# A change to a kernel

A Trainium2 kernel in raw Bass. Each change is traced through the code before it is run; then its result is given, and at the end why.

## The inputs

From the reference program:

~~~python
D_MODEL = 1024
BATCH = 1
SEQ = 1024
DEPTH = 1
MEM_LEN = 256
EXPAND = 2
D_MIX = EXPAND * D_MODEL
GLA_HEADS = 4
GLA_HEAD_K = 128
GLA_HEAD_V = 256
GLA_KEY_WIDTH = GLA_HEADS * GLA_HEAD_K
GLA_VAL_WIDTH = GLA_HEADS * GLA_HEAD_V
GLA_LOWRANK = 16
GLA_GATE_TAU = 16.0
HGRN_HEADS = 4
HGRN_HEAD_DIM = 128
HGRN_WIDTH = HGRN_HEADS * HGRN_HEAD_DIM
LB_FLOOR = 1e-30
XATTN_HEADS = 4
XATTN_HEAD_DIM = 128
XATTN_WIDTH = XATTN_HEADS * XATTN_HEAD_DIM
SPLIT_SIZES = (GLA_KEY_WIDTH, GLA_KEY_WIDTH, GLA_VAL_WIDTH, GLA_LOWRANK,
               HGRN_WIDTH, HGRN_WIDTH, HGRN_WIDTH,
               XATTN_WIDTH,
               D_MIX)
D_IN_PROJ = 6160
CHUNK = 16
NORM_EPS = 1e-6
GRID_W = 64
CTX_LEN = 256
N_MIXERS = 2
N_CONV_LAYERS = (DEPTH + N_MIXERS - 1) // N_MIXERS
N_DELTA_LAYERS = DEPTH // N_MIXERS
CONV_WIDTH = 31
DN_HEADS = 8
DN_HEAD_DIM = D_MODEL // DN_HEADS
DN_SHORT_CONV = 5
DN_CHUNK = 64
N_DIRS = 2
DN_QKV = 3 * D_MODEL
FFN_HIDDEN = 4 * D_MODEL
EPS = 1e-6
def setup_inputs(seed=0):
    out = dict(first_inputs(seed))
    for name, value in second_inputs(seed + 1).items():
        if name != "x":
            out[name + "_2"] = value
    return out
def setup_inputs(seed=0):
    import zlib
    import numpy as np
    out = dict(_drawn_inputs(seed))
    spreads = {}
    factors = {'gla_b_gate': 3.319,
     'norm1_g_2': 8.0,
     'norm2_g_2': 17.492,
     'final_g_2': 19.491,
     'conv_b_pw1_2': 8.0,
     'conv_b_dw_2': 8.0,
     'conv_ln_g_2': 23.051,
     'conv_ln_b_2': 23.63,
     'conv_b_pw2_2': 40.894}
    for name, (base, spread) in spreads.items():
        noise = np.random.default_rng([zlib.crc32(name.encode()), seed]).standard_normal(out[name].shape)
        drawn = base * np.exp(spread * noise) if base else spread * noise
        out[name] = __import__('jax').numpy.asarray(drawn.astype(out[name].dtype))
    for name, factor in factors.items():
        out[name] = (out[name] * factor).astype(out[name].dtype)
    return out
~~~

## The kernel

This version passes the check below. Parts that the changes do not touch are left out, as marked.

~~~python
from collections import Counter
from contextlib import ExitStack
import numpy as np
import concourse.bass as bass
from concourse import mybir
F32 = mybir.dt.float32
F32R = mybir.dt.float32r
U8 = mybir.dt.uint8
ALU = mybir.AluOpType
ACT = mybir.ActivationFunctionType
AXX = mybir.AxisListType.X
T = 1024
# ... lines 13 to 28 left out
NM_ = 5
# ... lines 30 to 41 left out
MOD_LATE = 5.0
NMOD = 5
TURN = 2.5
# ... lines 45 to 56 left out
def unit_plan():
    plan = [("glr",)]
    for h in range(4):
        plan += [("gq", h), ("gk", h), ("gv", h, 0), ("gv", h, 1)]
        if h == 0:
            plan += [("mk", i) for i in range(4)] + [("mv", i) for i in range(4)]
# ... lines 63 to 71 stand in the diff
    for h in range(2):
        for f in range(8):
            plan += [("pa", f, h), ("pg", f, h)]
    mlp = [[], []]
    for h in range(2):
        mlp[h] += [("w1", i, h) for i in range(GT)]
        for g in range(AHEAD_GROUPS):
            if g + 1 < AHEAD_GROUPS:
                mlp[h] += [("w1", (g + 1) * GT + i, h) for i in range(GT)]
            elif h:
# ... lines 82 to 107 left out
class Plan:
    def __init__(self):
        self.order, self.nth, self.kinds = [], {}, Counter()
# ... lines 111 to 113 left out
    def piece(self, kind, *a):
        for eng in ("dve", "pool"):
            model = "sq_add3" if kind == "sq_add" and a[0] == 3 else kind
            if model in COST[eng]:
                self.now[eng] = max(self.now[eng], 0 if kind in ("tap", "ptap") else self.now["pe"]) + COST[eng][model]
        self.kinds[kind] += 1
        self.nth[(kind,) + a] = self.kinds[kind]
        self.order.append((kind,) + a)
# ... lines 122 to 126 left out
def make_plan():
    P = Plan()
    piece, take = P.piece, P.take
    G, S, O = Ring([0, 1, 2]), Ring([3, 4]), Ring([6, 7])
    n_units = len(UNITS)
    loaded, split, ended = [4], [0], P.ended
    at_unit, put, window = [0], [], [3]
    now = P.now
    lanes = {"dve": [], "pool": []}
    ahead, pace = [AHEAD], [PASS]
    def u_split():
        q = split[0]
        while loaded[0] <= q:
# ... lines 140 to 146 left out
    def u_advance(j):
        while loaded[0] < min(n_units, j + NW) and loaded[0] - NW in ended:
            u_load()
        while split[0] < min(n_units, j + window[0], loaded[0]):
            u_split()
    def u_get(*kind):
        while put:
            ended[put.pop()] = ("put_back",)
        while is_ahead(UNITS[at_unit[0]]):
# ... lines 156 to 169 left out
    def later(us, work):
        due.append((now["pe"] + us, work))
        due.sort(key=lambda d: d[0])
    def after(us, *a):
        later(us, lambda: piece(*a))
    def next_due():
        due.pop(0)[1]()
    credit, rate, turn = [0.0, 0.0], [0.5, 0.0], [0]
    def tick(us):
        while due and now["pe"] >= due[0][0]:
            next_due()
        credit[0] += rate[0] * us
        while credit[0] >= 1.0 and (bg or bg2):
# ... lines 183 to 186 left out
        while credit[1] >= 1.0 and bg3:
            credit[1] -= step_in(bg3)
        now["pe"] += us
        for lane in lanes:
            while lanes[lane] and now[lane] < now["pe"] + ahead[0]:
# ... lines 192 to 212 left out
    def mixed_up_to(n):
        while len(bg) > n:
            step_in(bg)
    def crossed_up_to(n):
        while len(bg3) > n:
            step_in(bg3)
    def drain(upto=0):
        while bg3 and (bg or bg2):
# ... lines 221 to 223 left out
        while len(bg) > upto:
            step()
        while bg2 and not upto:
# ... lines 227 to 236 left out
    def project(kind, out, n, before=None):
# ... lines 238 to 307 left out
    while not R_done[0] or len(bg2) > 1:
# ... lines 309 to 314 left out
    def finish_later(n, hh):
        started[n >= 8, hh] += 1
        def rms():
            piece("rms", n, hh)
            later(LATER[1], scale)
        def scale():
            piece("scale", n, hh)
            later(LATER[2], turn)
        tiles = 2 if n < 4 else 1
        def turn():
            while P.kinds["turn_o"] - P.kinds["ot_store"] > 4 - tiles:
                next_due()
# ... lines 327 to 330 left out
            later(LATER[3], store)
# ... lines 332 to 334 left out
        later(LATER[0], rms)
    def osb_ready(n, hh):
        while fin_n[n >= 8, hh] < started[n >= 8, hh]:
            next_due()
        while n == 8 and fin_n[False, 1] < 4:
            if due:
                next_due()
            else:
                step_in(bg)
    def linear(n):
# ... lines 345 to 357 left out
        assert ("v_out", n if n < 4 else 4 + (n - 4) // 2, 3) in P.nth
# ... lines 359 to 398 left out
    def memory():
        while bg2:
# ... lines 401 to 445 left out
    def recurrent(n):
# ... lines 447 to 449 left out
        after(FORGET[0], "forget_sig", n, 1)
        def forget():
            piece("forget", n)
            later(FORGET[2], lambda: bg.append(linear(n)))
        later(FORGET[0] + FORGET[1], forget)
    recurrent(4)
    values(4, "hi", 0)
# ... lines 457 to 459 left out
    recurrent(6)
    values(5, "hi", 1)
    recurrent(7)
    rate[0], rate[1] = RATE[2], CROSS[1]
    queries(2)
# ... lines 465 to 471 stand in the diff
            gate_unit[e] = u_get("gate", e)
        name = ("mix", e, h)
        take(ring[0], *name)
        gemm("proj", gate_unit[e], (name,), 8)
        if h:
            u_done(gate_unit[e], "mix", e, 1)
    def mix_out(e, h, first=True):
# ... lines 479 to 486 stand in the diff
            mix_out(e, h)
    mod = {"n": 0, "done": None}
    def mod_sum(least=1):
        if mod["done"] is None:
            return
# ... lines 492 to 498 left out
    def mods(n):
        mod_sum()
        for i in range(mod["n"], min(96, mod["n"] + n)):
            piece("mod", i)
            if i + NMOD < 96:
                after(MOD_LATE, "mod_load", i + NMOD)
            if i % 8 == 7:
                mod_sum(0)
                mod["done"] = (i // 8, 0)
        mod["n"] = min(96, mod["n"] + n)
# ... lines 509 to 513 left out
    def add_sq(which, f, h):
# ... lines 515 to 520 left out
        P.square[which, f, h] = (i, sq["last"].get(i))
        sq["last"][i] = (which, f, h)
        piece("sq", which, f, h)
        if which == 3 and f < 7:
            after(2.5, "sq_add", which, f, h)
        elif not is_last_square(which, f):
# ... lines 527 to 552 left out
                    out_done(out, g, f, h, last)
                if h:
                    u_done(j, out, g, 2 * j2 + 1, 1)
            if h == 0:
                between()
    rate[0] = RATE[3]
# ... lines 559 to 582 stand in the diff
    P.before_mod = max((n for n in P.use if P.use[n][0] == 5), key=lambda n: P.use[n][1])
    for i in range(NMOD):
# ... lines 585 to 600 stand in the diff
    S = O
    def modulated(which, h):
        for k in range(8):
            piece(which + "_mul", h, k)
            if k:
                piece(which + "_lo", h, k - 1)
            piece(which + "_hi", h, k)
# ... lines 608 to 622 left out
    for g in range(NG):
        if g < NG - 1:
            for j2 in range(4):
                out_pair("wo", "wo_out", g, j2, None)
                mods(NMOD)
        else:
            mods(96)
            mod_sum(0)
            piece("w1_col")
# ... lines 632 to 639 stand in the diff
    B = Ring([0, 1, 2, 3])
    up_free = [True] * 10
    pace[0], window[0] = 0.2275, NW
    co_done, hurry = {}, [False]
    rate[0] = 1.0
    def conv_dve(f, h):
# ... lines 646 to 666 left out
    def together(kinds, names):
        js = [u_get(*kind) for kind in kinds]
# ... lines 669 to 684 left out
    def means(h):
        take(S, "mean", h)
        left = list(range(8))
        while left:
# ... lines 689 to 695 left out
    def until(us):
        while now["pe"] < us and not hurry[0]:
# ... lines 698 to 730 left out
    for h in range(2):
        for f in range(8):
            while not up_free[(8 * h + f) % 10]:
# ... lines 734 to 755 left out
    def beside(work, taps):
        for n, _ in enumerate(work):
# ... lines 758 to 761 left out
    while not all((f, 0) in co_done for f in range(8)):
        lanes_step()
    hurry[0] = True
    while bg:
# ... lines 766 to 837 left out
    while not all((f, 1) in co_done for f in range(8)):
# ... lines 839 to 877 left out
    for b, name in P.before_conv.items():
        P.after_conv |= {n for n in P.use if P.use[n] == (b, P.use[name][1] + 1)}
    return P
# ... lines 881 to 889 left out
    def wait_ge(self, sem, count):
        if self.seen.get(id(sem), 0) < count:
            self.eng.wait_ge(sem, count)
            self.seen[id(sem)] = count
def build_program(nc, wall, wmod, xT, memT, vecs, gup, ident_d, masks_d, out, oscr, parts):
    es = ExitStack()
    with es:
# ... lines 897 to 899 left out
        def at(name, cols, dt, off):
            assert off + cols * size[dt] <= END, (name, off + cols * size[dt] - END)
            return nc.alloc_sbuf_tensor_at(name, [128, cols], dt, offset=off)
# ... lines 903 to 906 left out
        P = make_plan()
        nth, use, ended = P.nth, P.use, P.ended
        sig = Signals(nc, es)
# ... lines 910 to 912 left out
        K4 = 4096
        hb0 = base[0]
        HB = take("HB", 2 * 8 * T, F32R)
        WH = take("WH", NW * 1024, F32R)
        wl0 = base[0]
        WL = take("WL", NW * 1024, F32R)
        RAW = at("RAW", NW * 1024, F32, wl0)
# ... lines 920 to 925 left out
        res0 = base[0]
# ... lines 927 to 937 left out
        def cut(x, h):
            return x[:, h * 512:(h + 1) * 512]
# ... lines 940 to 958 left out
        xsq = [at(f"p0sq{i}", 1024, F32, x0 + i * K4) for i in (1, 2, 4, 5)]
        xacc = at("p0acc", 1024, F32, x0 + 3 * K4)
        dg0 = at("p0dg", 1024, F32, x0 + 4 * K4)
        macc, mdg = (at(f"mem{i}", 256, F32, x0 + 8 * K4 + i * 1024) for i in range(2))
        msq, mtm = ([at(f"mem{n}{i}", 256, F32, o + i * 1024) for i in range(2)]
                    for n, o in (("sq", x0 + 6 * K4), ("tm", x0 + 8 * K4 + 2048)))
        mraw = at("mraw", 8 * 256, F32, x0 + 9 * K4)
        mhl = [at("mhi", 8 * 256, F32R, x0 + 11 * K4), at("mlo", 8 * 256, F32R, x0 + 15 * K4)]
        mst = at("mst", 448, F32, x0 + 17 * K4)
        gupt = at("gupt", 512, F32, x0 + 17 * K4 + 2048)
        XQ = [at("XQ0", 1024, F32, x0 + 8 * K4), at("XQ1", 1024, F32, x0 + 16 * K4 + 2048)]
        o = x0 + K4
        KT_ = at("KT", 1024, F32, o)
        VB = [at(f"VB{i}", 2048, F32, o + (1 + 2 * i) * K4) for i in range(2)]
        ST = at("ST", 768, F32, o + 5 * K4)
        GLR = at("GLR", 1024, F32, o + 6 * K4)
        DUMP = at("DUMP", 256, F32, x0 + 18 * K4)
# ... lines 976 to 978 left out
        MK = at("MK", 1024, F32, o + 4 * K4)
        MV = at("MV", 1024, F32, o + 5 * K4)
        PP = at("PP", 768, F32, o + 6 * K4)
        PT = at("PT", 512, F32, o + 6 * K4 + 3072)
        sets = [[at(f"set{i}{n}", 1024, F32, res0 + (3 * i + a) * K4) for a, n in enumerate("qkg")] for i in range(2)]
        TB = at("TB", 1024, F32, res0 + 6 * K4)
        AB = at("AB", 1024, F32, res0 + 7 * K4)
# ... lines 986 to 993 left out
        def sums_of(n):
            return (R1, R2) if n >= 8 else (SS, RS)
        def decay(n, l, hh):
            if l == 0:
                return half(sets[n % 2][2], hh)
# ... lines 999 to 1006 stand in the diff
        MRAW = at("MODRAW", NMOD * 512, F32, xo + 14 * K4 + 4096)
        ACC = {1: at("ACC1", 1024, F32, xo + 2 * K4), 2: at("ACC2", 1024, F32, xo + 3 * K4)}
        SQ = {1: [at(f"SQP{i}", 512, F32, xo + i * 2048) for i in range(4)]}
        SQ[2] = SQ[1]
        DG = at("DG", 1024, F32, xo + 14 * K4)
        TM = [at(f"TM{i}", 512, F32, xo + 6 * K4 + i * 2048) for i in range(4)]
# ... lines 1013 to 1015 left out
        CO = [[at(f"CO{f}", 512, F32, x0 + (2 + f) * K2) for f in range(8)],
              [at(f"COB{f}", 512, F32, x0 + 18 * K2 + (8 + f) % 10 * UPW * 4 if f not in BY_POOL[1] else
                  x0 + 21 * K2 + 10 * UPW * 4 if f == BY_POOL[1][0] else hb0 + (8 + f) * K4 + K2) for f in range(8)]]
        YT = [[at(f"YT{h}{i}", 512, F32, (x0 + (10 + i) * K2, hb0 + (4 + i) * K4 + K2)[h]) for i in range(4)] for h in range(2)]
        LNDG = [at(f"LNDG{h}", 512, F32, (x0 + 14 * K2, hb0 + 3 * K4 + K2)[h]) for h in range(2)]
# ... lines 1021 to 1023 left out
        PR = [at(f"PR{i}", 512, F32, o) for i, o in enumerate((x0 + 18 * K2 + 10 * UPW * 4, x0 + 19 * K2 + 10 * UPW * 4,
                                                              x0 + 15 * K2, hb0 + K2, hb0 + K4 + K2,
# ... lines 1026 to 1032 left out
        def acc_of(which, h):
            return BANKS[use["acc3", h][0]] if which == 3 else cut(ACC[which], h)
# ... lines 1035 to 1042 left out
        FIN = [at(f"FIN{i}", 1024, F32, hb0 + i * K4) for i in range(8)]
# ... lines 1044 to 1048 left out
        for q, u in enumerate(UNITS):
            kind = "parts" if is_split(u) else "raw"
            at_slot[kind, q % NW] += 1
            (parts_n if is_split(u) else raw_n)[q] = at_slot[kind, q % NW]
        back_n = {q: 1 + sum(is_ahead(UNITS[p]) for p in range(q % NW, q, NW)) for q, u in enumerate(UNITS) if is_ahead(u)}
        back_of = {u[1:]: q for q, u in enumerate(UNITS) if is_ahead(u)}
        def generation(j):
            return {"pa": 1, "pg": 1, "pw2": 2, "w1": 3}.get(UNITS[j][0], 0)
        ot_n = {}
# ... lines 1058 to 1063 stand in the diff
        fin_n = {p[1:]: i for i, p in enumerate(p for p in P.order if p[0] == "rms")}
        def wait_full(w, *name):
            b, i = use[name]
            w.wait_ge(full[b], i)
        def wait_taken(w, *name):
            b, i = use[name]
            w.wait_ge(taken[b], i)
        def wait_unit_read(w, q):
# ... lines 1072 to 1074 left out
            elif name[0] == "mv_end" and name[1] < 3:
# ... lines 1076 to 1081 left out
        def pe_program(pe):
            w = Waits(pe)
            def start(name, first=True):
# ... lines 1085 to 1087 left out
                if name in P.after_conv:
                    w.wait_ge(sig["taps_end"], P.kinds["taps_end"])
# ... lines 1090 to 1110 left out
            def proj(j, k, nk, names):
                hi, lo = weights(j)
                ks = slice(k * 128, k * 128 + 128)
                gen = generation(j)
                for n, (a, part) in enumerate(((hi, 0), (hi, 1), (lo, 0))):
# ... lines 1116 to 1145 left out
            def mk(h, k, j):
                bank, done = start(("mk_out", h), k == 0)
                hi, lo = weights(j)
                w.wait_ge(sig["m_lo"], k + 1)
                for n, (a, part) in enumerate(((hi, 0), (hi, 1), (lo, 0))):
# ... lines 1151 to 1156 left out
            def mv(k, m, j):
                bank, done = start(("mv_out", m), k == 0)
                hi, lo = weights(j)
                w.wait_ge(sig["m_lo"], k + 1)
                for n, (part, b) in enumerate(((0, hi), (1, hi), (0, lo))):
# ... lines 1162 to 1167 left out
                elif k % 2 and m:
                    i.then_inc(sig["mv_unit"], 1)
            def values(v, hf, tl, k, j):
                bank, done = start(("v_out", v, hf), tl == 0 and k == 0)
                hi, lo = weights(j)
                t = 2 * hf + tl
                for n, (part, b) in enumerate(((0, hi), (1, hi), (0, lo))):
# ... lines 1175 to 1268 left out
            def pairs(j, k, f, names, rhs, wait_rhs):
                hi, lo = weights(j)
                ks = slice(k * 256 + f % 2 * 128, k * 256 + f % 2 * 128 + 128)
                for n, (a, part) in enumerate(((hi, 0), (hi, 1), (lo, 0))):
# ... lines 1273 to 1281 left out
            def wo(j, k, nk, names, g, f):
                e = 4 * g + k
                def wait_mix(part, h):
                    w.wait_ge(sig["mix_lo" if part else "mix_hi"], nth["mix", e, h])
                pairs(j, k, f, names, lambda part, h: cut(MX[e % NM_][part], h), wait_mix)
# ... lines 1287 to 1313 left out
            def all_sums(which, h):
# ... lines 1315 to 1321 left out
                for n, src in enumerate((acc, SQ[which][P.square[which, 7, h][0]][:, :])):
# ... lines 1323 to 1336 left out
            def n1_row(h):
                row(("n1_row", h), cut(DG, h), "n1_row")
            def n3_row(h):
                row(("n3_row", h), DG3[h][:, :], "n3_row")
            def n4_row(h):
                row(("n4_row", h), cut(DG4, h), "n4_row")
# ... lines 1343 to 1359 left out
            work = dict(proj=proj, x_sum=x_sum, x_row=x_row, m_sum=m_sum, m_row=m_row, mk=mk, mv=mv, values=values,
                        gate_up=gate_up, diag=diag, level=level, turn_k=turn_k, chunk=chunk, turn_o=turn_o,
                        x_score=x_score, x_turn=x_turn, x_value=x_value, wo=wo, w2=w2, mod_sum=mod_sum, n1_sum=n1_sum,
# ... lines 1363 to 1367 left out
            for kind, *a in P.order:
                if kind in work:
                    work[kind](*a)
        def wait_out_product(w):
            wait_full(w, "wo_out", 3, 7, 1)
            w.wait_ge(sig["mix_m"], nth["mix", 15, 1])
            w.wait_ge(sig["mix_lo"], nth["mix", 15, 1])
# ... lines 1375 to 1380 left out
        def wait_conv_over(w):
            w.wait_ge(sig["taps_end"], P.kinds["taps_end"])
            w.wait_ge(sig["ptap"], P.kinds["ptap"])
# ... lines 1384 to 1390 left out
        def set_free(w, n):
            if n < 2:
                wait_x_done(w)
            elif n < 8:
                wait_full(w, "o", n - 2, 7)
            elif n < 10:
# ... lines 1397 to 1413 left out
        osq_n = {p[1:]: i + 1 for i, p in enumerate(p for p in P.order if p[0] in ("chunk", "x_value"))}
        added, add_n, n = {}, {}, 0
        for p in P.order:
# ... lines 1417 to 1420 left out
        pool_taps = [p[1:] for p in P.order if p[0] == "ptap"]
        product_of, had = [], {}
        for n, (f, h, k) in enumerate(pool_taps):
# ... lines 1424 to 1427 left out
        def square_ready(w, which, f, h):
            if which < 3:
                wait_taken(w, "wo_out", 3, f, h)
                w.wait_ge(sig["mix_m"], nth["mix", 15, 1])
                w.wait_ge(sig["mix_lo"], nth["mix", 15, 1])
            elif which == 3:
# ... lines 1434 to 1441 left out
        def act_program(ac):
# ... lines 1443 to 1459 left out
            def x_row(h):
                b, i = use["x_row", h]
                wait_full(w, "x_row", h)
                copy(cut(R, h), BANKS[b]).then_inc(taken[b], 1)
# ... lines 1464 to 1482 left out
            def mv_out(m):
                b, i = use["mv_out", m]
                wait_full(w, "mv_out", m)
                copy(cut(MV, m), BANKS[b]).then_inc(taken[b], 1)
            def gate_up(h, hf):
# ... lines 1488 to 1490 left out
                ac.activation(cut(sets[h % 2][2], hf), BANKS[b], ACT.Abs, bias=vcol("b_gate", h)).then_inc(sig["gate_abs"], 1)
# ... lines 1492 to 1571 left out
            def silu_c():
                ac.activation(sc, vcols("c", 8), ACT.Silu).then_inc(sig["silu_c"], 1)
            def mod_load(i):
                if i < NMOD:
                    wait_mixers_done(w)
                else:
# ... lines 1578 to 1584 stand in the diff
                if e >= NM_:
                    wait_full(w, "wo_out", (e - NM_) // 4, 7, 1)
                elif e >= 2:
                    wait_mixers_done(w)
                elif e:
                    wait_full(w, "x_score", 10, 7)
                copy(cut(MX[m][0], h), cut(ga, h)).then_inc(sig["mix_hi"], 1)
# ... lines 1592 to 1600 left out
            def sq(which, f, h):
                square_ready(w, which, f, h)
                i, before = P.square[which, f, h]
                if before is not None and is_last_square(*before[:2]):
                    wait_full(w, f"n{before[0]}_sum", before[2])
                elif before is not None:
# ... lines 1607 to 1609 left out
            def m1_hi(h, k):
# ... lines 1611 to 1614 left out
                wait_full(w, "mix", 15, 1)
# ... lines 1616 to 1627 left out
            def glu(f, h):
# ... lines 1629 to 1631 left out
                if n < 2:
                    w.wait_ge(sig["mix_m"], nth["mix", 15, 1])
# ... lines 1634 to 1704 left out
            work = dict(x_hi_lo=x_hi_lo, split=split, x_square=x_square, x_row=x_row, m_square=m_square, m_tile=m_tile,
                        mk_out=mk_out, mv_out=mv_out, gate_up=gate_up, gate_log=gate_log, gate_exp=gate_exp, v_out=v_out,
                        bounds=bounds, forget_sig=forget_sig, turn_k=turn_k, chunk=chunk, turn_o=turn_o, x_score=x_score,
                        x_turn=x_turn, x_value=x_value, silu_c=silu_c, mod_load=mod_load, mix=mix, sq_first=sq_first, sq=sq, m1_hi=m1_hi,
# ... lines 1709 to 1713 left out
            for kind, *a in P.order:
                if kind in work:
                    work[kind](*a)
        def dve_program(dv):
            w = Waits(dv)
            def tt(o, a, b, op):
                return dv.tensor_tensor(o, a, b, op)
# ... lines 1721 to 1728 left out
            def x_hi_lo(k):
                w.wait_ge(sig["x_hi"], k + 1)
                w.wait_ge(sig[f"d_x{k}"], 16)
                stt(hb(1, k), xr[k], vcol("norm_w", k), hb(0, k).bitcast(F32), ALU.mult, ALU.subtract).then_inc(sig["x_lo"], 1)
            def x_square(k):
                w.wait_ge(sig["d_vec"], 16)
                if k:
# ... lines 1736 to 1738 left out
                    tt(xacc[:, :], xacc[:, :], xsq[(k - 1) % 4][:, :], ALU.add).then_inc(sig["x_add"], 1)
# ... lines 1740 to 1745 left out
            def x_diag():
                w.wait_ge(sig["d_ident"], 16)
                w.wait_ge(sig["x_pow"], 1)
                tt(*spread_of(dg0[:, :], xr_r, 8), ALU.mult).then_inc(sig["x_diag"], 1)
            def m_square():
                for k in range(1, 8):
# ... lines 1752 to 1754 left out
                    tt(macc[:, :], macc[:, :], msq[k % 2][:, :], ALU.add).then_inc(sig["m_add"], 1)
            def m_sum():
                mean_plus_eps(mr, ("m_sum",), slice(0, 2), D)
            def m_diag():
                w.wait_ge(sig["m_pow"], 1)
                tt(*spread_of(mdg[:, :], mr, 2), ALU.mult).then_inc(sig["m_diag"], 1)
            def m_tile(k):
# ... lines 1762 to 1770 left out
                tt(mhl[1][:, ks], tm, mhl[0][:, ks].bitcast(F32), ALU.subtract).then_inc(sig["m_lo"], 1)
            def glr(h):
# ... lines 1773 to 1776 left out
                tt(cut(GLR[0:16, :], h), BANKS[b][0:16, :], cut(R[0:16, :], h), ALU.mult).then_inc(taken[b], 1)
            def scaled(name, n, hf, which, scale):
# ... lines 1779 to 1782 left out
                o = cut(XQ[n % 2] if n >= 8 else sets[n % 2][which], hf)
                if scale == 1.0:
                    tt(o, BANKS[b], cut(R, hf), ALU.mult).then_inc(taken[b], 1)
                else:
                    stt(o, BANKS[b], scale, cut(R, hf), ALU.mult, ALU.mult).then_inc(taken[b], 1)
# ... lines 1788 to 1797 left out
            def gate_sub(h, hf):
                b, i = use["gate_up", h, hf]
                g = cut(sets[h % 2][2], hf)
                w.wait_ge(sig["gate_min"], 2 * h + hf + 1)
                w.wait_ge(sig["gate_ln"], h + 1)
                tt(g, BANKS[b], g, ALU.subtract).then_inc(taken[b], 1)
            def bounds():
                lb_ = vcols("lb", 4)
                tt(ex, lb_, lb_, ALU.subtract).then_inc(sig["lb0"], 1)
# ... lines 1807 to 1809 left out
                tt(pr, pr, ex, ALU.mult).then_inc(sig["lb"], 1)
                w.wait_ge(sig["lb"], 2)
                tt(ex, pr, pr, ALU.subtract).then_inc(sig["lb"], 1)
# ... lines 1813 to 1822 left out
            def diag(n, hh):
# ... lines 1824 to 1830 left out
                tt(half(q, hh), half(q, hh), half(g, hh), ALU.mult).then_inc(sig["diag_q"], 1)
                tt(half(AB, hh).rearrange("p (c n) -> p c n", c=4), BANKS[b].rearrange("p (c n) -> p c n", c=4),
                   ident[:, :].unsqueeze(1).to_broadcast([128, 4, 128]), ALU.mult).then_inc(taken[b], 1)
            def level(n, l, hh):
# ... lines 1835 to 1848 left out
                tt(qv, qv, d[:, :, 0:1].to_broadcast([128, nb, H]), ALU.mult)
                tt(kv, kv, d[:, :, 1:2].to_broadcast([128, nb, H]), ALU.mult).then_inc(sig["level_k"], 1)
                tt(decay(n, l + 1, hh).unsqueeze(2), d[:, :, 0:1], d[:, :, 1:2], ALU.mult).then_inc(sig["level_t"], 1)
# ... lines 1852 to 1884 left out
            def x_score(n, t):
                b, i = use["x_score", n, t]
                wait_full(w, "x_score", n, t)
                if n > 8:
                    wait_taken(w, "x_score", n - 1, t)
                dv.tensor_reduce(NM[:, t:t + 1], BANKS[b][:, 0:256], AXX, ALU.min).then_inc(sig["x_min"], 1)
                wait_taken(w, "x_score", n, t)
# ... lines 1892 to 1908 stand in the diff
                w.wait_ge(sig[f"d_mod{i % NMOD}"], 16 * (i // NMOD + 1))
                if i:
                    w.wait_ge(sig["mod"], i)
                if k == 0:
                    w.wait_ge(sig["silu_c"], 1)
                    if c == 0:
                        wait_taken(w, *P.before_mod)
                    ts(acc, src, sc[:, 0:1], None, ALU.mult).then_inc(sig["mod"], 1)
                elif k < 7:
# ... lines 1918 to 1924 left out
            def mod_sum(c):
# ... lines 1926 to 1928 left out
                tt(modcol[:, cs], BANKS[b][:, 0:4], vcols("b_mod", 48)[:, cs], ALU.add).then_inc(taken[b], 1)
            def wo_out(g, f, h):
# ... lines 1931 to 1936 left out
                tt(rh(f, h), rh(f, h), BANKS[b], ALU.add).then_inc(taken[b], 1)
            def sq_add(which, f, h):
                i, before = P.square[which, f, h]
# ... lines 1940 to 1944 left out
                if leaves_psum(which, f):
                    if h:
                        wait_full(w, "n3_sum", 0)
                    tt(ACC[3][:, :], acc, SQ[which][i][:, :], ALU.add).then_inc(taken[use["acc3", h][0]], 1)
                else:
                    tt(acc, acc, SQ[which][i][:, :], ALU.add).then_inc(sig["sq_add"], 1)
            def w1_col():
# ... lines 1952 to 1954 left out
                tt(A1, A1, vcols("n1", 8), ALU.mult).then_inc(sig["w1_col"], 1)
                w.wait_ge(sig["w1_col"], 2)
                tt(W1, A1, vcols("fin_w", 8), ALU.mult).then_inc(sig["w1_col"], 1)
            def n1_sum(h):
                mean_plus_eps(hs(R1, h), ("n1_sum", h), slice(4 * h, 4 * h + 4), D)
                w.wait_ge(sig["n1_pow"], 2 * h + 1)
                tt(hs(RR, h), hs(R1, h), hs(R1, h), ALU.mult).then_inc(sig["n1_rr"], 1)
# ... lines 1962 to 1964 left out
                tt(hs(R2, h), hs(RR, h), BANKS[b][:, 4 * h:4 * h + 4], ALU.mult).then_inc(taken[b], 1)
# ... lines 1966 to 1968 left out
                tt(hs(RR, h), hs(R1, h), hs(R2, h), ALU.mult).then_inc(sig["n1_rr"], 1)
            def n1_row(h):
# ... lines 1971 to 1973 left out
                tt(*spread_of(cut(DG, h), hs(RR, h), 4), ALU.mult).then_inc(sig["n1_row"], 1)
# ... lines 1975 to 1986 left out
            def m1_lo(h, k):
                w.wait_ge(sig["m1_hi"], nth["m1_hi", h, k])
                stt(hb(1, k, h), TM[(8 * h + k) % 4][:, :], modcol[:, k:k + 1], hb(0, k, h).bitcast(F32), ALU.add,
                    ALU.subtract).then_inc(sig["m1_lo"], 1)
# ... lines 1991 to 1997 left out
            def m2_lo(h, k):
                w.wait_ge(sig["m2_hi"], nth["m2_hi", h, k])
                stt(hb(1, k, h), TN[h][k % 2][:, :], modcol[:, 24 + k:25 + k], hb(0, k, h).bitcast(F32), ALU.add,
                    ALU.subtract).then_inc(sig["m2_lo"], 1)
# ... lines 2002 to 2012 left out
            def tap_(f, h, k):
# ... lines 2014 to 2017 left out
                if k < 2:
                    if n <= 2:
                        wait_taken(w, *P.before_conv[4 + k])
                        w.wait_ge(sig["mod"], 96)
                    elif k == 0:
# ... lines 2023 to 2039 left out
            def taps_end(f, h):
                co = CO[h][f][:, :]
                w.wait_ge(sig["tap"], nth["tap", f, h, TAPS - 1])
                tt(co, co, BANKS[5], ALU.add).then_inc(sig["taps_end"], 1)
            def r1_dg(h):
# ... lines 2045 to 2048 left out
                tt(*spread_of(DGR[:, :], hs(R1, h), 4), ALU.mult).then_inc(sig["r1_dg"], 1)
# ... lines 2050 to 2064 left out
            def ln_r(h):
# ... lines 2066 to 2073 left out
                tt(*spread_of(LNDG[h][:, :], hs(RV, h), 4), ALU.mult).then_inc(sig["ln_r"], 1)
            def z_mul(h, f):
# ... lines 2076 to 2079 left out
                tt(c, c, BANKS[b], ALU.mult).then_inc(taken[b] if f == 7 else sig["z_mul"], 1)
            def z_lo(h, f):
                w.wait_ge(sig["z_hi"], nth["z_hi", h, f])
                wait_product(w, h)
                tt(hb(1, f, h), CO[h][f][:, :], hb(0, f, h).bitcast(F32), ALU.subtract).then_inc(sig["z_lo"], 1)
            def gbv():
                wait_mod(w, 4, 5)
                tt(GBV, modcol[:, 16:24], vcols("b_pw2", 8), ALU.mult).then_inc(sig["gbv"], 1)
            def a2():
# ... lines 2089 to 2091 left out
                tt(A2, A2, vcols("n2", 8), ALU.mult).then_inc(sig["a2"], 1)
# ... lines 2093 to 2100 left out
            def n3_row(h):
                w.wait_ge(sig["n3_pow"], h + 1)
                w.wait_ge(sig["z_lo"], 8 * h + 8)
                tt(*spread_of(DG3[h][:, :], hs(R3, h), 4), ALU.mult).then_inc(sig["n3_row"], 1)
            def hid_lo(i, h):
# ... lines 2106 to 2110 left out
                tt(HID[i % NH][1][h][:, :], BANKS[b], HID[i % NH][0][h][:, :].bitcast(F32), ALU.subtract).then_inc(taken[b], 1)
# ... lines 2112 to 2122 left out
            def n4_row(h):
                w.wait_ge(sig["n4_pow"], h + 1)
                wait_full(w, "hid", 4 * HG - 1, 1)
                tt(*spread_of(cut(DG4, h), hs(R4, h), 4), ALU.mult).then_inc(sig["n4_row"], 1)
# ... lines 2127 to 2132 left out
            work = dict(x_hi_lo=x_hi_lo, x_square=x_square, mask=mask, x_sum=x_sum, x_diag=x_diag, m_square=m_square,
                        m_sum=m_sum, m_diag=m_diag, m_tile=m_tile, glr=glr, q_out=q_out, k_out=k_out, f_out=f_out,
                        gate_up=gate_up, gate_sub=gate_sub, bounds=bounds, forget=forget, diag=diag, level=level,
                        chunk=chunk, rms=rms, scale=scale, x_score=x_score, mix_r=mix_r, mix=mix, mod=mod, mod_sum=mod_sum,
# ... lines 2137 to 2141 left out
            for kind, *a in P.order:
                if kind in work:
                    work[kind](*a)
        def pool_program(po):
            w = Waits(po)
            def root(o, made):
                n = o.shape[1]
                po.tensor_tensor(o, o, mhalf[:, 0:n], ALU.pow).then_inc(sig[made], 1)
            def split(q):
                raw, hi, lo = RAW[:, slot(q)], WH[:, slot(q)], WL[:, slot(q)]
# ... lines 2152 to 2155 left out
                po.tensor_tensor(lo, raw, hi.bitcast(F32), ALU.subtract).then_inc(sig[f"w_lo{q % NW}"], 1)
# ... lines 2157 to 2160 left out
                wait_taken(w, "m_sum")
                root(mr, "m_pow")
            def rms(n, hh):
                w.wait_ge(sig["rms"], nth["rms", n, hh])
                root(hs(sums_of(n)[1], hh), "rms_pow")
# ... lines 2166 to 2172 stand in the diff
                w.wait_ge(sig["n1_b"], h + 1)
                root(hs(R2, h), "n1_pow")
            def pads(late):
                wait_out_product(w)
                if late:
                    wait_full(w, "n1_row", 1)
                for up in (UP[8:] if late else UP[:8]):
                    po.memset(seg(up[:, :])[:, :, 0:PAD], 0.0)
                    i = po.memset(seg(up[:, :])[:, :, PAD + SEG:SEGP], 0.0)
                i.then_inc(sig["pads"], 1)
            def ptap(f, h, k):
# ... lines 2184 to 2190 left out
                po.tensor_tensor(co, co, product_of[n][0][:, :], ALU.add).then_inc(sig["ptap"], 1)
# ... lines 2192 to 2200 left out
            work = dict(split=split, x_sum=x_sum, m_sum=m_sum, rms=rms, mix=mix,
                        n1_sum=n1_sum, pads=pads, ptap=ptap, ln_r=ln_r, n3_sum=n3_sum, n4_sum=n4_sum)
            po.memset(ones[:, :], 1.0).then_inc(sig["ones"], 1)
            po.memset(mhalf, -0.5).then_inc(sig["mhalf"], 1)
            w.wait_ge(sig["mhalf"], 1)
            for kind, *a in P.order:
                if kind in work:
                    work[kind](*a)
        def sp_program(sp):
            w = Waits(sp)
            def load_x(k):
                sp.dma_start(xr[k], xT[:, k, :]).then_inc(sig[f"d_x{k}"], 16)
            def load(q):
                if q >= NW:
                    wait_unit_read(w, q - NW)
                if is_split(UNITS[q]):
# ... lines 2217 to 2220 left out
                    sp.dma_start(WH[:, slot(q)].bitcast(F32), parts[n, 0, :, :]).then_inc(sig[f"d_hi{q % NW}"], 16)
                    sp.dma_start(WL[:, slot(q)].bitcast(F32), parts[n, 1, :, :]).then_inc(sig[f"d_lo{q % NW}"], 16)
                else:
                    sp.dma_start(RAW[:, slot(q)], wall[WALL.index(contents(UNITS[q])), :, :]).then_inc(sig[f"d_raw{q % NW}"], 16)
            def put_back(q):
                n = AHEAD_UNITS.index(contents(UNITS[q]))
                w.wait_ge(sig[f"w_hi{q % NW}"], raw_n[q])
                sp.dma_start(parts[n, 0, :, :], WH[:, slot(q)].bitcast(F32)).then_inc(sig[f"d_back{q % NW}"], 16)
                w.wait_ge(sig[f"w_lo{q % NW}"], raw_n[q])
                sp.dma_start(parts[n, 1, :, :], WL[:, slot(q)].bitcast(F32)).then_inc(sig[f"d_back{q % NW}"], 16)
            def ot_store(n, hh, f):
                m = ot_n[n, hh, f]
                e = 2 * n + f if n < 4 else 4 + n
                wait_taken(w, "turn_o", n, hh, f)
                sp.dma_start(oscr[e, :, hh * 512:(hh + 1) * 512], OT[m % 4][:, :]).then_inc(sig[f"d_ot{m % 4}"], 16)
            def oi_load(e):
# ... lines 2237 to 2247 stand in the diff
                    wait_taken(w, "n4_row", h)
                else:
                    w.wait_ge(sig["final"], 7 * h + k + 1)
                sp.dma_start(out[k * 128:(k + 1) * 128, h * 512:(h + 1) * 512], rh(k, h)).then_inc(sig["d_out"], 16)
            work = dict(load=load, put_back=put_back, ot_store=ot_store, oi_load=oi_load, res_load=res_load, final=final)
            load_x(0)
            sp.dma_start(vec[:, 0:8], vecs[:, 0:8]).then_inc(sig["d_nw"], 16)
# ... lines 2255 to 2258 left out
            sp.dma_start(vec[:, 8:NV], vecs[:, 8:NV]).then_inc(sig["d_vec"], 16)
            sp.dma_start(ident[:, :], ident_d).then_inc(sig["d_ident"], 16)
            load(2)
            sp.dma_start(mraw[:, :], memT).then_inc(sig["d_mem"], 16)
            sp.dma_start(mst[:, :], masks_d).then_inc(sig["d_mask"], 16)
            sp.dma_start(gupt[0:16, :], gup).then_inc(sig["d_gup"], 16)
            load(3)
            for kind, *a in P.order:
# ... lines 2267 to 2285 left out
def lay_out(inputs):
# ... lines 2287 to 2291 left out
    at = 0
    for n, c in (("gq", 512), ("gk", 512), ("gv", 1024), ("glr", 16), ("hq", 512), ("hf", 512), ("hi", 512),
                 ("xq", 512), ("gate", 2048)):
# ... lines 2295 to 2299 left out
    for i, u in enumerate(WALL):
# ... lines 2301 to 2303 left out
        elif n == "mv":
            t = cols(kv, 512, 512, 2 * u[1], 2)
        elif n == "glr":
            wall[i].reshape(128, 8, 128)[:, :, 0:16] = cols(w_in, OFF["glr"], 16)
            continue
        elif n in ("gv", "hi"):
            t = cols(w_in, OFF[n] + u[1] * 256, 256, 4 * u[2], 4)
        elif n in OFF:
            t = cols(w_in, OFF[n] + u[1] * 128, 128)
        elif n == "wo":
            t = cols(w_out, u[2] * 256, 256, 4 * u[1], 4)
        elif n == "pa":
            t = cols(pw1, u[1] * 128, 128)
        elif n == "pg":
            t = cols(pw1, 1024 + u[1] * 128, 128)
        elif n == "pw2":
            t = cols(pw2, u[1] * 128, 128)
        elif n == "w1":
            t = cols(w1, u[1] * 128, 128)
        elif n == "w2":
# ... lines 2324 to 2348 left out
def kernel(**inputs):
# ... lines 2350 to 2355 left out
    oscr = nc.dram_tensor("oscr", (16, 128, T), F32, kind="Internal").ap()
    parts = nc.dram_tensor("parts", (len(AHEAD_UNITS), 2, 128, 1024), F32, kind="Internal").ap()
    build_program(nc, *aps, out, oscr, parts)
    r = run_bass_kernel_spmd(nc, [arrays], core_ids=[0])
    return np.ascontiguousarray(r.results[0]["outT"].T)[None]
~~~

## The check

Each version is built for the chip and then run in the instruction-level simulator with its race detector on. The run must end, and the outputs must be finite and agree with the reference within bounds. A version can fail by a data race, a semaphore race, a deadlock, NaN or inf, wrong values, a read of memory that it has not written, or a refusal by the build. The simulator fills memory that was never written with NaN and refuses most reads of bytes that still belong to an earlier tile.

## Change 1, to the kernel above

~~~diff
--- before.py
+++ after.py
@@ -63,9 +63,9 @@
     plan += [("hq", 0), ("hf", 0), ("hi", 0, 0), ("hi", 0, 1), ("xq", 0), ("hq", 1), ("hf", 1), ("xq", 1)]
     plan += [("hq", 2), ("hf", 2), ("hi", 1, 0), ("hi", 1, 1), ("hq", 3), ("hf", 3), ("xq", 2), ("xq", 3)]
     ahead = [("ahead", kind, f) for f in range(8) for kind in ("pa", "pg")]
-    stage = [("gate", e) for e in range(5)]
+    stage = [("gate", e) for e in range(6)]
     for g in range(NG):
-        stage += [("wo", g, j) for j in range(4)] + [("gate", e) for e in range(4 * g + 5, min(4 * g + 9, 16))]
+        stage += [("wo", g, j) for j in range(4)] + [("gate", e) for e in range(4 * g + 6, min(4 * g + 10, 16))]
     for n, u in enumerate(stage):
         plan += [u] + (ahead[n // 2:n // 2 + 1] if n % 2 == 0 and n // 2 < 15 else [ahead[15]] if n == 1 else [])
     assert all(u in plan for u in ahead)
@@ -465,7 +465,7 @@
     queries(3)
     ring, gate_unit = [G], {}
     def oi_load(e):
-        if e < 16:
+        if 4 <= e < 16:
             piece("oi_load", e)
     def gate_product(e, h):
         if h == 0:
@@ -479,8 +479,10 @@
         if first:
             piece("mix_r", e, h)
         piece("mix", e, h)
-        if h and e + 2 < 16:
-            after(MOD_LATE, "oi_load", e + 2)
+        if h and e >= 4:
+            later(MOD_LATE, lambda: oi_load(e + 2))
+        elif h and e < 2:
+            later(MOD_LATE, lambda: oi_load(e + 4))
     def mixed(e):
         for h in range(2):
             gate_product(e, h)
@@ -559,24 +561,22 @@
     for h in range(2):
         gate_product(0, h)
     mixed_up_to(0)
-    oi_load(0)
-    oi_load(1)
+    for i in range(4):
+        piece("oi_load", i)
     gate_product(1, 0)
     for e, h in ((0, 0), (0, 1), (1, 0)):
         piece("mix_r", e, h)
     gate_product(1, 1)
     piece("mix_r", 1, 1)
-    for h in range(2):
-        gate_product(2, h)
+    for e, h in ((2, 0), (2, 1), (3, 0)):
+        gate_product(e, h)
+        piece("mix_r", e, h)
     crossed_up_to(0)
     piece("silu_c")
-    for n, (e, h) in enumerate(((0, 0), (0, 1), (1, 0), (1, 1))):
-        later(TURN * n, lambda e=e, h=h: mix_out(e, h, False))
-    later(3 * TURN, lambda: piece("mix_r", 2, 0))
-    gate_product(3, 0)
-    while P.kinds["mix_r"] < 5:
-        next_due()
+    for n in range(8):
+        later(TURN * n, lambda n=n: mix_out(n // 2, n % 2, False))
     gate_product(3, 1)
+    piece("mix_r", 3, 1)
     drain()
     while sum(fin_n.values()) < sum(started.values()) or P.kinds["ot_store"] < P.kinds["turn_o"] or P.kinds["mix"] < 4:
         next_due()
@@ -585,16 +585,18 @@
         piece("mod_load", i)
     for f in range(8):
         after(4.0 * f, "res_load", f)
-    piece("mix_r", 2, 1)
     for h in range(2):
-        mix_out(2, h, False)
-    piece("mix_r", 3, 0)
-    gate_product(4, 0)
-    for h in range(2):
-        mix_out(3, h, h > 0)
-    mix_out(4, 0)
-    gate_product(4, 1)
-    mix_out(4, 1)
+        gate_product(4, h)
+        piece("mix_r", 4, h)
+    gate_product(5, 0)
+    while P.kinds["mix"] < 8:
+        next_due()
+    piece("mix_r", 5, 0)
+    mix_out(4, 0, False)
+    mods(NMOD)
+    gate_product(5, 1)
+    piece("mix_r", 5, 1)
+    mix_out(4, 1, False)
     mods(NMOD)
     B = Ring([0, 1, 2, 3, 4])
     ring[0] = B
@@ -632,8 +634,16 @@
             out_pair("wo", "wo_out", g, 0, (1, 2))
             rate[0] = 1.0
             out_halves("wo", "wo_out", g, (1, 2), lambda: bg.append(between_blocks(0)))
-        for e in range(4 * g + 5, min(4 * g + 9, 16)):
-            mixed(e)
+        for e in range(4 * g + 5, min(4 * g + 10, 16)):
+            if e == 4 * g + 5:
+                for h in range(2):
+                    mix_out(e, h, False)
+            elif e < 4 * g + 9:
+                mixed(e)
+            else:
+                for h in range(2):
+                    gate_product(e, h)
+                    piece("mix_r", e, h)
             mods(NMOD)
     drain()
     P.before_conv = {b: max((n for n in P.use if P.use[n][0] == b), key=lambda n: P.use[n][1]) for b in (4, 5)}
@@ -999,8 +1009,8 @@
             o = 512 * hh + sum(256 >> i for i in range(l - 1))
             return TB[:, o:o + (256 >> (l - 1))]
         xo = x0 + K4
-        GA = [at(f"GA{i}", 1024, F32, xo + i * K4) for i in range(2)]
-        OI = [at(f"OI{i}", 1024, F32, xo + (2 + i) * K4) for i in range(2)]
+        GA = [at(f"GA{i}", 1024, F32, (xo + i * K4, res0 + (4 + i) * K4)[i > 1]) for i in range(4)]
+        OI = [at(f"OI{i}", 1024, F32, (xo + (2 + i) * K4, res0 + (2 + i) * K4)[i > 1]) for i in range(4)]
         MX = [(at(f"MXH{i}", 1024, F32R, xo + (4 + 2 * i) * K4), at(f"MXL{i}", 1024, F32R, xo + (5 + 2 * i) * K4))
               for i in range(NM_)]
         MACC = [at(f"MACC{i}", 512, F32, xo + 14 * K4 + i * 2048) for i in range(2)]
@@ -1058,6 +1068,12 @@
         for p in P.order:
             if p[0] == "turn_o":
                 ot_n[p[1:]] = len(ot_n)
+        def mix_buf(e):
+            return e if e < 4 else e % 2
+        def mix_last(e):
+            return e - 4 if e < 6 else e - 2
+        def oi_n(e):
+            return 1 if e < 4 else e // 2
         def e_tiles(e):
             n, f = (e // 2, e % 2) if e < 8 else (e - 4, 0)
             return [(n, hh, f) for hh in range(2)]
@@ -1578,7 +1594,7 @@
                     w.wait_ge(sig["mod"], i - NMOD + 1)
                 ac.dma_start(MRAW[:, i % NMOD * 512:i % NMOD * 512 + 512], wmod[i, :, :]).then_inc(sig[f"d_mod{i % NMOD}"], 16)
             def mix(e, h):
-                ga, m = GA[e % 2], e % NM_
+                ga, m = GA[mix_buf(e)], e % NM_
                 wait_taken(w, "mix", e, h)
                 ac.activation(cut(ga, h), cut(ga, h), ACT.Silu).then_inc(sig["mix_silu"], 1)
                 w.wait_ge(sig["mix_m"], nth["mix", e, h])
@@ -1892,17 +1908,17 @@
                 dv.reciprocal(SE[:, t:t + 1], SE[:, t:t + 1]).then_inc(sig["x_rcp"], 1)
             def mix_r(e, h):
                 b, i = use["mix", e, h]
-                ga = cut(GA[e % 2], h)
+                ga = cut(GA[mix_buf(e)], h)
                 wait_full(w, "mix", e, h)
                 wait_full(w, "o", 7, 7)
-                if e >= 2:
-                    w.wait_ge(sig["mix_lo"], nth["mix", e - 2, 1])
+                if e >= 4:
+                    w.wait_ge(sig["mix_lo"], nth["mix", mix_last(e), 1])
                 tt(ga, BANKS[b], cut(R, h), ALU.mult).then_inc(taken[b], 1)
             def mix(e, h):
-                ga = cut(GA[e % 2], h)
+                ga = cut(GA[mix_buf(e)], h)
                 w.wait_ge(sig["mix_silu"], nth["mix", e, h])
-                w.wait_ge(sig[f"d_oi{e % 2}"], 16 * (e // 2 + 1))
-                tt(ga, ga, cut(OI[e % 2], h), ALU.mult).then_inc(sig["mix_m"], 1)
+                w.wait_ge(sig[f"d_oi{mix_buf(e)}"], 16 * oi_n(e))
+                tt(ga, ga, cut(OI[mix_buf(e)], h), ALU.mult).then_inc(sig["mix_m"], 1)
             def mod(i):
                 c, k = i // 8, i % 8
                 acc, src = BANKS[5], MRAW[:, i % NMOD * 512:i % NMOD * 512 + 512]
@@ -2166,7 +2182,7 @@
             def mix(e, h):
                 hi, lo = MX[e % NM_]
                 w.wait_ge(sig["mix_hi"], nth["mix", e, h])
-                po.tensor_tensor(cut(lo, h), cut(GA[e % 2], h), cut(hi, h).bitcast(F32), ALU.subtract).then_inc(sig["mix_lo"], 1)
+                po.tensor_tensor(cut(lo, h), cut(GA[mix_buf(e)], h), cut(hi, h).bitcast(F32), ALU.subtract).then_inc(sig["mix_lo"], 1)
             def n1_sum(h):
                 wait_taken(w, "n1_sum", h)
                 root(hs(R1, h), "n1_pow")
@@ -2237,11 +2253,15 @@
                 for t in e_tiles(e):
                     w.wait_ge(sig[f"d_ot{ot_n[t] % 4}"], 16 * (ot_n[t] // 4 + 1))
                 wait_full(w, "o", 7, 7)
-                if e >= 2:
-                    w.wait_ge(sig["mix_m"], nth["mix", e - 2, 1])
-                sp.dma_start(OI[e % 2][:, :], oscr[e, :, :]).then_inc(sig[f"d_oi{e % 2}"], 16)
+                if e >= 4:
+                    w.wait_ge(sig["mix_m"], nth["mix", mix_last(e), 1])
+                sp.dma_start(OI[mix_buf(e)][:, :], oscr[e, :, :]).then_inc(sig[f"d_oi{mix_buf(e)}"], 16)
             def res_load(f):
                 wait_mixers_done(w)
+                if f >= 6:
+                    w.wait_ge(sig["mix_lo"], nth["mix", f - 4, 1])
+                elif f >= 4:
+                    w.wait_ge(sig["mix_m"], nth["mix", f - 2, 1])
                 load_x(f)
             def final(h, k):
                 if k == 7:
~~~

### Trace

1. The diff, hunk by hunk.
 - `unit_plan`: `stage` starts with six gates; each group then adds gates 4g+6 to 4g+9.
 - `oi_load`, `mix_out`: the follow-up load becomes e+4 after e = 0, 1, none after e = 2, 3, and e+2 from e = 4.
 - First block: four `oi_load` pieces; `mix_r` for e = 2, 3 moves early; eight `mix_out` calls are spaced by TURN.
 - Second block: gates 4 and 5, with their `mix_r`, around `mix_out(4, …)` and two `mods`.
 - Group loop: 4g+5 only finishes, three units are mixed, 4g+9 is gated ahead.
 - `GA`, `OI` grow to four: GA[2], GA[3] at res0+6·K4 and +7·K4; OI[2], OI[3] at res0+4·K4 and +5·K4.
 - `mix_buf`, `mix_last`, `oi_n` index buffers, waits and counts on ACT, DVE, Pool and SP; semaphores `d_oi2`, `d_oi3` are new.
 - `res_load` gains waits for f ≥ 4.

2. Weight order. The stage is gates 0–5, wo group 0, gates 6–9, wo 1, gates 10–13, wo 2, gates 14, 15, wo 3. The code runs gates 0–3, 4 and 5 before the loop. At g=0, `range(5, 10)` finishes 5, mixes 6, 7, 8 and gates 9. At g=1, `range(9, 14)` finishes 9, mixes 10–12 and gates 13. At g=2, `range(13, 16)` finishes 13 and mixes 14 and 15 (both below 17). At g=3 the range is empty. Requests match the list. There are still 32 stage entries, so ahead[0..14] go at even n and ahead[15] at n = 1.

3. Counts. Buffer 0 holds e = 0, 4, 6, …, 14; `oi_n` gives 1, 2, 3, …, 7. Buffer 1 holds 1, 5, 7, …, 15, again 1 to 7. Buffers 2 and 3 get one load each. `mix_last(4)=0`, `(5)=1`, `(6)=4`, `(9)=7`, `(15)=13`: each names the buffer's previous holder. A reload waits for `mix_m` of that holder, which itself passed its `d_oi` wait, so two loads on one semaphore never overlap. Load triggers 0→4, 1→5, 4→6, up to 13→15 each fire once; 16 and 17 are dropped by `4 <= e < 16`. The lambdas take `e` from `mix_out`'s parameter, so late binding does no harm.

4. Do the new bytes still hold mixer data? `sets[1]` has k at res0+4·K4 and g at +5·K4; TB and AB are at +6·K4 and +7·K4. The odd set's last user is n = 7, since n ≥ 8 puts queries in `XQ`. `oi_load` and `mix_r` both keep `wait_full(w, "o", 7, 7)`. `set_free` accepts that same kind of event for reusing a set. TB and AB are written on DVE; AB's PE use for n = 7 feeds its output product. Some chunk lines are not printed, but no printed reader outlives that event.

5. Does the residual reload trample them? The f−2 and f−4 arithmetic fits eight K4 tiles at res0, although the definition of `xr` is not printed. `res_load(4)` and `(5)` hit OI[2], OI[3] and wait for `mix_m` of (2,1) and (3,1), the last reads of OI. `res_load(6)` and `(7)` hit GA[2], GA[3] and wait for `mix_lo` of (2,1), (3,1): Pool's is GA's last read and comes after ACT's `mix_hi`. Tiles 0–3 hold no new buffer.

6. Can those SP waits block the loads that feed them? Pieces of `mix` through (3,1) are due within 17.5 us of the scheduling point t1. `res_load(4)` is due 16 us after a later point, reached only once the fourth mix, due at t1+7.5, has been put down. That is at about t1+21.1, after every mix below 4 in `due` order. Their OI loads are already at the front of SP, so no cycle forms.

7. DVE order for gates run ahead. `mix_r(4, 0)` waits for `mix_lo` of (0,1), the second mix; the first `while` demands four mixes already in the order. `mix_r(5, 0)` comes after `while P.kinds["mix"] < 8`. In the loop, `mix_r(9, 0)` waits on mix 7, put down before it. Bank ring G has three banks: (0,0), (0,1), (1,0) fill them, then `mix_r` frees them ahead of (1,1), and each later product has its `mix_r` directly behind it or before the next product. No `mix_r` waits on a later DVE piece.

8. MX slots. `mix_out(5)` uses MX[0] and waits for `wo_out` (0,7,1); it is now issued after group 0's wo. e = 9 uses MX[4], and `(9-5)//4 = 1` waits on group 1, finished before its `mix_out` at g=1. Both close.

9. The risky place is `wait_mixers_done` on ACT for e ≥ 2. Formerly `mix_out(2, …)` stood behind the `while` that empties the finishing chain. Now mix(2,0) is merely due at t1+10 us. If that wait covers the last `turn_o`, and ACT's `turn_o` piece came later than mix(2,0), ACT would wait on itself. Is it later? The last crossing half starts its rms, scale and turn chain by `crossed_up_to(0)`, before t1, and `due` is sorted, so the chain comes first if LATER[0]+LATER[1]+LATER[2] is under about 10 us. The LATER values and the wait's body are not printed. An `ot_store` put down slightly later is on SP, where nothing ahead of it depends on mix(2,0). The printed lines show no cycle, but this remains open.

10. `mods`. There is one extra call before the wo groups. mod(0) still waits for `silu_c`, put down earlier, and for `P.before_mod`; `mod_load(5)` waits for mod count 1. DVE alone runs `mod` in order, and the `mods` calls still finish the count. A mod sum merely falls earlier.

11. Operands. The new tiles are SBUF fp32 at the same shapes; Pool reads only SBUF, which the Trainium skill's GPSIMD page requires. DMA waits use full multiples of 16, the only value that its DMA page says means all data has landed.

12. Weighing. Buffer indices, counts and reload guards close. The riskiest new access is `res_load` over GA[2] and GA[3], closed by `w.wait_ge(sig["mix_lo"], nth["mix", f - 4, 1])`. The rival is a deadlock at step 9, which rests on constants out of sight. The forecast is a pass, with deadlock as the main alternative.

Verdict before the run: it passes the check (chance of passing: 71 in 100).

### Result

The version deadlocked.

~~~text
DeadlockException: Deadlock detected!
simulate(): machine quiescent with 25 timeline(s) still parked — deadlock:
  Core 0: DVE waits for ACT, ACT waits for DVE.
  Core 0: DVE is stuck at I-15971 (EventSemaphore, just before kernel.py:1738): d_mod0 (Sem205) is 96 and must be >= 112. ACT I-12503 (DMACopy, kernel.py:1595) would add 16, but comes 2 instructions after I-12499, where ACT is stuck; 13 more instructions would add to it.
  Core 0: ACT is stuck at I-12499 (Activation, kernel.py:1599): taken1 (Sem109) is 33 and must be >= 34. DVE I-15987 (TensorTensor, kernel.p
~~~

## Trying a fix

DVE needs `d_mod0` at 112 = 16·(30//5+1), so it stands at `mod(30)`. ACT's `mod_load(30)` is behind the activation waiting for `taken1` 34, which DVE I-15987 supplies, likely `mix_r(6, 0)`; the message is cut there. Recount: two `mods` calls before the groups and four after group 0's out pairs put down mods 0–29. Load 30 is due MOD_LATE = 5.0 after `mod(25)`. Branch `e == 4 * g + 5` now has no `gate_product`, so no PE time passes before its added-up seventh `mods` puts down `mod(30)`. Gate 6 follows, and ACT's `mix(6, 0)` gets ahead of load 30. A repair can let PE time pass between `mods` calls. Skipping the call after a finish-only step does so for every group, keeping the gates ahead.

~~~diff
--- before.py
+++ after.py
@@ -645,5 +645,6 @@
                     gate_product(e, h)
                     piece("mix_r", e, h)
-            mods(NMOD)
+            if e > 4 * g + 5:
+                mods(NMOD)
     drain()
     P.before_conv = {b: max((n for n in P.use if P.use[n][0] == b), key=lambda n: P.use[n][1]) for b in (4, 5)}
~~~

Each remaining call in the `e` loop follows two gate products, so the loads due after 5.0 are put down before the mods that need them. Three calls go, leaving 2 + 12 + 4 + 4 + 2 = 24; twenty suffice for 96 mods. The closer pair before the groups stays, since DVE got past mods 5–9 in the run. Buffers and semaphore counts are unchanged. A race over the new tiles, or another deadlock after mod 30, may still be hidden, but a pass is likelier. Chance of passing: 79 in 100.

The patched version passed the check.

The run confirms that the cycle is gone and that the later groups run through; the patched version was not run on a chip. The patch cures the fault and adds no wait. It gives up three `mods` places, one in each of groups 0 to 2, and keeps the gates run ahead, the new buffers and the extra call before the loop. That two gate products plan enough PE time for loads due after 5.0 rests on durations in left-out lines; the pass agrees with it. The two calls before the loop are the place to watch: only `gate_product(5, 1)` takes planned PE time between them, and both runs got past them.

## Why change 1 failed

The rule is the code's: each engine runs `P.order` in order, so a piece must not precede the load it needs while that load stands behind something waiting on a piece behind the first. After `mods`, a load is put down when planned PE time reaches its due time or when a loop calls `next_due()`; change 1 has neither between the last `out_pair`'s call and the call after the finish-only step. Before the change, `mixed(4 * g + 5)` ran two gate products between the last `out_pair`'s call and the next, and so protected these lines.

A chip would hang as well: in-order streams and an unsatisfiable set of waits, which the Trainium skill's page "Debugging Trainium Hangs" names as a cause.

The trace in hindsight. Step 10 went wrong in its close, "A mod sum merely falls earlier." Its other sentences do not carry that conclusion. It followed `mod_load(5)`'s wait for a mod count but never asked where in `P.order` each load falls against the `mod` needing it and ACT's `mix`. It also counted only the extra call before the groups, and missed one more in each of groups 0 and 1, whose ranges grew from four units to five.

Step 1's "4g+5 only finishes" dropped the `mods(NMOD)` that follows. Step 2 had the facts: 5 only finishes, so no product separates that call from the last `out_pair`'s. Numbering the calls gives 25–29 and 30–34 back to back against `MOD_LATE = 5.0`. In the kernel before the change, the calls at the same places covered 20–24 and 25–29, with two gate products between them.

Step 7's "No `mix_r` waits on a later DVE piece" is insufficient: the cycle runs through ACT. Step 9 suspected a deadlock at another place, `mix_out(2, …)`; the patched version keeps that order and passed. Step 12's forecast of a pass was therefore wrong, and its one named deadlock risk was the wrong one.

To carry over. When a planner change adds or moves calls that consume loads queued on a time delay, or changes the work between them, place each load in the order against its consumer, and check what stands ahead of the load on its issuing engine.
